# A change to a kernel

A Trainium2 kernel in raw Bass for eight cores. Each change is traced through the code before it is run; then its result is given, and at the end why.

## The inputs

From the reference program:

~~~python
D_MODEL = 1024
BATCH = 8
SEQ = 2048
DEPTH = 4
N_META = 16
EXPAND = 2
D_INNER = EXPAND * D_MODEL
POOL_WINDOWS = (2, 4, 8, 16)
N_POOL_GROUPS = len(POOL_WINDOWS)
POOL_GROUP = D_INNER // N_POOL_GROUPS
GLA_HEADS = 4
GLA_DK_TOTAL = D_INNER // 2
GLA_DK = GLA_DK_TOTAL // GLA_HEADS
GLA_DV = D_INNER // GLA_HEADS
GATE_RANK = 16
GATE_TAU = 16.0
CHUNK = 64
EPS = 1e-6
N_POOL_LAYERS = (DEPTH + 1) // 2
N_GLA_LAYERS = DEPTH // 2
GLA_IN = 2 * GLA_DK_TOTAL + 2 * D_INNER + GATE_RANK
kernel_name = "hybrid_pool_gla_meta_trunk"
def setup_inputs(seed: int = 0) -> dict:
    key = jax.random.key(seed)
    ks = jax.random.split(key, 16)
    f32 = jnp.float32
    nrm = lambda k, shape, s: jax.random.normal(k, shape, f32) * s
    return {
        "x": nrm(ks[0], (BATCH, SEQ, D_MODEL), 1.0),
        "meta": nrm(ks[1], (N_META, D_MODEL), 1.0),
        "final_norm": 1.0 + nrm(ks[2], (D_MODEL,), 0.02),
        "pool_norm": 1.0 + nrm(ks[3], (N_POOL_LAYERS, D_MODEL), 0.02),
        "pool_w_in": nrm(ks[4], (N_POOL_LAYERS, D_MODEL, 2 * D_INNER), D_MODEL ** -0.5),
        "pool_w_grp": nrm(ks[5], (N_POOL_LAYERS, N_POOL_GROUPS, POOL_GROUP, POOL_GROUP), POOL_GROUP ** -0.5),
        "pool_scale": 1.0 + nrm(ks[6], (N_POOL_LAYERS, D_INNER), 0.02),
        "pool_w_out": nrm(ks[7], (N_POOL_LAYERS, D_INNER, D_MODEL), D_INNER ** -0.5),
        "gla_norm": 1.0 + nrm(ks[8], (N_GLA_LAYERS, D_MODEL), 0.02),
        "gla_w_in": nrm(ks[9], (N_GLA_LAYERS, D_MODEL, GLA_IN), D_MODEL ** -0.5),
        "gla_w_gate2": nrm(ks[10], (N_GLA_LAYERS, GATE_RANK, GLA_DK_TOTAL), GATE_RANK ** -0.5),
        "gla_b_gate": nrm(ks[11], (N_GLA_LAYERS, GLA_DK_TOTAL), 0.1),
        "gla_head_norm": 1.0 + nrm(ks[12], (N_GLA_LAYERS, D_INNER), 0.02),
        "gla_w_out": nrm(ks[13], (N_GLA_LAYERS, D_INNER, D_MODEL), D_INNER ** -0.5),
    }
~~~

## The kernel

This version passes the check below. Parts that the changes do not touch are left out, as marked.

~~~python
from contextlib import ExitStack
import numpy as np
import concourse.bass as bass
import concourse.mybir as mybir
from concourse.bass_utils import run_bass_kernel_spmd
F32 = mybir.dt.float32
BF16 = mybir.dt.bfloat16
AF = mybir.ActivationFunctionType
ALU = mybir.AluOpType
D = 1024
SEQ = 2048
NMETA = 16
L = SEQ + NMETA
# ... lines 14 to 19 left out
BLOCKS = [(0, 144)] + [(144 + 256 * k, 256) for k in range(7)] + [(1936, 128)]
NB = len(BLOCKS)
CHUNKS = [[(0, 16), (16, 128)]] + [[(0, 128), (128, 128)]] * 7 + [[(0, 128)]]
# ... lines 23 to 29 left out
    def up(self, key, by=1):
        self.n += by
        assert key not in self.val and (self.seen is None or self.seen[key] == self.n)
        self.val[key] = self.n
        return self.sem, by
    def at(self, key):
        return self.sem, (1 if self.seen is None else self.seen[key])
# ... lines 37 to 108 left out
def program(nc, seen):
# ... lines 110 to 121 left out
    sb = lambda name, shape, dtype: E(nc.sbuf_tensor(name, shape, dtype))
    hS = sb("h", [128, 8 * L], F32)
    hB = hS[:, 0:8 * 144].rearrange("p (k n) -> p k n", k=8)
    hR = [hS[:, 8 * 144 + 1024 * i:8 * 144 + 1024 * i + 1024] for i in range(15)]
# ... lines 126 to 181 left out
    x_in = [signal("x_in%d" % b) for b in range(NB)]
# ... lines 183 to 201 left out
    hn_in = [signal("hn_in%d" % c) for c in range(2)]
# ... lines 203 to 208 left out
    def hn_ready(h, li, b):
        if b == 0:
            h.wait_ge(*hn_done.at((li, 0, 7)))
        else:
            for c in range(len(CHUNKS[b])):
                h.wait_ge(*hn_in[c].at((li, b)))
# ... lines 215 to 263 left out
    def pe(h):
# ... lines 265 to 270 left out
        def z(t, halves=(0, 1)):
            li, g, b = T[t]
            ui, s = 4 * li + g, g % 2
            c0, n = BLOCKS[b]
            pool = li % 2 == 0
            if by_token(t):
                Wz = Wt[s][2][:, :].rearrange("p (kc n) -> p kc n", kc=8)
                for c, (o, m) in enumerate(CHUNKS[b]):
                    if g == 0:
                        hn_ready(h, li, b)
                    bank(c, (sz_gated, (t, c)))
                    for kc in range(8):
                        ins = h.matmul(PS[c][:, :], lhsT=hnT[:, kc, c0 + o:c0 + o + m], rhs=Wz[:, kc, :], start=kc == 0, stop=kc == 7)
                    ins.then_inc(*z_full.up((t, c)))
                return
            for k in halves:
                if b == 0:
                    for q in ((2 * k, 2 * k + 1) if pool else range(4)):
                        h.wait_ge(*w_in[s][1 if pool else 2][q].at((ui, "z")))
                if g == 0:
                    hn_ready(h, li, b)
                bank(k, (y_gated, (t, k)) if pool else (sz_gated, (t, k)))
                pz = iview(k, n)
                for f in range(2):
                    for kc in range(8):
                        w = (Wt[s][1][:, :].rearrange("p (k kc n) -> p k kc n", k=2, kc=8)[:, k, kc, f * 128:(f + 1) * 128] if pool else
                             Wt[s][2][:, :].rearrange("p (kc n) -> p kc n", kc=8)[:, kc, (2 * k + f) * 128:(2 * k + f + 1) * 128])
                        ins = h.matmul(pz[:, f, :], lhsT=w, rhs=hnT[:, kc, c0:c0 + n], start=kc == 0, stop=kc == 7)
                ins.then_inc(*z_full.up((t, k)))
        def u(t):
            li, g, b = T[t]
            ui, s = 4 * li + g, g % 2
            c0, n = BLOCKS[b]
            Wc = Wt[s][0][:, :].rearrange("p (kc n) -> p kc n", kc=8)
            for k in range(2):
# ... lines 306 to 311 left out
                for f in range(2):
                    for kc in range(8):
                        ins = h.matmul(pu[:, f, :], lhsT=Wc[:, kc, (2 * k + f) * 128:(2 * k + f + 1) * 128], rhs=hnT[:, kc, c0:c0 + n],
                                       start=kc == 0, stop=kc == 7)
                ins.then_inc(*u_full.up((t, k)))
        def outp(t, now):
            li, g, b = T[t]
            ui, s = 4 * li + g, g % 2
            n, lo = BLOCKS[b][1], lo_of(t)
            w = n - lo
            Wo = Wt[s][2 if li % 2 == 0 else 3][:, :].rearrange("p (oc n) -> p oc n", oc=4)
            if b == 0:
                for q in range(4):
                    h.wait_ge(*(w_in[s][2][q].at((ui, "o")) if li % 2 == 0 else wo_scaled.at((ui, q))))
            if by_token(t):
                for landed in outputs_in(t):
                    h.wait_ge(*landed)
            else:
                h.wait_ge(*(f_step.at((t, "y")) if li % 2 == 0 else y_scaled.at(t)))
            for gg in range(pieces(t)):
                p = out_bank(now, gg)
                bank(p, (added, (t, gg)))
                if b > 0:
                    o = CHUNKS[b][gg // 2][0]
                    for kc in range(4):
                        ins = h.matmul(PS[p][:, :], lhsT=Y[t % 3][:, kc, o:o + 128], rhs=Wo[:, kc, 512 * (gg % 2):512 * (gg % 2) + 512], start=kc == 0, stop=kc == 3)
                    ins.then_inc(*out_full.up((t, gg)))
                    continue
                po = PS[p][:, 0:2 * w].rearrange("p (f m) -> p f m", f=2)
                for f in range(2):
                    for kc in range(4):
                        ins = h.matmul(po[:, f, :], lhsT=Wo[:, kc, (2 * gg + f) * 128:(2 * gg + f + 1) * 128], rhs=Y[t % 3][:, kc, lo:n],
                                       start=kc == 0, stop=kc == 3)
                ins.then_inc(*out_full.up((t, gg)))
        def fold(ui, mt, p):
# ... lines 347 to 349 left out
            if mt == 0:
                for q in ((2, 3) if ui == 0 else (0, 1)):
                    h.wait_ge(*w_in[1 if ui == 0 else s][2][q].at((ui, "g")))
            if mt % 4 == 0:
                for q in range(2):
                    h.wait_ge(*w_in[s][3][mt // 2 + q].at((ui, "u")))
            bank(p, (fold_out, (ui, mt)))
            for fc in range(4):
                ins = h.matmul(PS[p][:, :], lhsT=wu(s)[:, mt // 4, fc, (mt % 4) * 128:(mt % 4 + 1) * 128], rhs=wgv[:, fc, :], start=fc == 0, stop=fc == 3)
            ins.then_inc(*fold_full.up((ui, mt)))
# ... lines 360 to 365 left out
        def rank(lb, p):
            c0, n = BLOCKS[lb[1]]
# ... lines 368 to 371 left out
            for e_ in range(2):
                for q in range(4):
                    ins = h.matmul(PS[p][32 * q:32 * q + 32, 0:n], lhsT=Wglr[:, 2 * q + e_, :], rhs=hnT[:, 2 * q + e_, c0:c0 + n], start=e_ == 0, stop=e_ == 1)
            ins.then_inc(*rank_full.up(lb))
        def gates(t):
            li, g, b = T[t]
            c0, n = BLOCKS[b]
# ... lines 379 to 384 left out
            for dc in range(2):
                ins = h.matmul(pg[:, dc, :], lhsT=wg2[:, (g % 2) * 256 + dc * 128:(g % 2) * 256 + (dc + 1) * 128], rhs=glrT[:, c0:c0 + n], start=True, stop=True)
            ins.then_inc(*gate_full.up(t))
        def qk(t, which):
            li, g, b = T[t]
            ui, s = 4 * li + g, g % 2
            c0, n = BLOCKS[b]
# ... lines 392 to 401 left out
            for dc in range(2):
                for kc in range(8):
                    ins = h.matmul(pq[:, dc, :], lhsT=Wm[:, kc, dc * 128:(dc + 1) * 128], rhs=hnT[:, kc, c0:c0 + n], start=kc == 0, stop=kc == 7)
            ins.then_inc(*(k_full if which == "k" else q_full).up(t))
        def v(t, c):
            li, g, b = T[t]
            ui, s = 4 * li + g, g % 2
            c0 = BLOCKS[b][0] + CHUNKS[b][c][0]
            Wv = Wt[s][1][:, :].rearrange("p (kc n) -> p kc n", kc=8)
            if b == 0 and c == 0:
                for q in range(4):
                    h.wait_ge(*w_in[s][1][q].at((ui, "v")))
            p = (2, 4)[c]
            bank(p, (v_out, (t, c)))
            if b == 0 and c == 0:
                for e_ in range(2):
                    for q in range(4):
                        ins = h.matmul(PS[p][32 * q:32 * q + 32, :], lhsT=hnT[:, 2 * q + e_, c0:c0 + 32], rhs=Wv[:, 2 * q + e_, :], start=e_ == 0, stop=e_ == 1)
                ins.then_inc(*v_full.up((t, c)))
                return
            for kc in range(8):
                ins = h.matmul(PS[p][:, :], lhsT=hnT[:, kc, c0:c0 + 128], rhs=Wv[:, kc, :], start=kc == 0, stop=kc == 7)
            ins.then_inc(*v_full.up((t, c)))
        def att(t):
            par = t % 2
            h.wait_ge(*q_done.at(t))
            bank(3, (am_done, (t, todo(t)[-1][0])))
            for c, o, m in todo(t):
                for dc in range(2):
                    ins = h.matmul(PS[3][:, o:o + m], lhsT=keys_of(t, dc, c), rhs=qe[par][:, dc, o:o + m], start=dc == 0, stop=dc == 1)
            ins.then_inc(*att_full.up(t))
        def kv(t, c):
            li, g, b = T[t]
            if FIRST[b] + c == 16:
                return
            gc = gchunk(t, c)
            h.wait_ge(*v_out.at((t, c)))
            for dc in range(2):
                h.wait_ge(*kd_waits(t, c, dc))
                p = KV_BANK[c][dc]
                bank(p, (s_done, (t, c, dc)))
                h.matmul(PS[p][:, :], lhsT=kd[t % 2][:, dc, c, :], rhs=vb[gc % 3][:, :], start=True, stop=True).then_inc(*kv_full.up((t, c, dc)))
        def core(t, c):
            li, g, b = T[t]
            if c not in [i[0] for i in todo(t)]:
                return
            o, m = CHUNKS[b][c]
            par, gc, first = t % 2, gchunk(t, c), FIRST[b] + c == 0
            h.wait_ge(*am_done.at((t, c if b in (0, NB - 1) else 1)))
            h.wait_ge(*v_out.at((t, c)))
            if not first:
                h.wait_ge(*sb_done.at(before(t, c, 1) + (1,)))
            bank(5, (yt_done, (t, c)))
            if by_token(t):
                h.matmul(PS[5][:, :], lhsT=am[par][:, o:o + m], rhs=vb[gc % 3][:, :], start=True, stop=False)
                for dc in range(2):
                    ins = h.matmul(PS[5][:, :], lhsT=qe[par][:, dc, o:o + m], rhs=Sb[(gc + 1) % 2][dc][:, :], start=False, stop=dc == 1)
                ins.then_inc(*core_full.up((t, c)))
                return
            po = PS[5][:, 0:4 * m].rearrange("p (f m) -> p f m", f=4)
            for ec in range(4):
                ins = h.matmul(po[:, ec, :], lhsT=vb[gc % 3][:, ec * 128:(ec + 1) * 128], rhs=am[par][:, o:o + m], start=True, stop=first)
                if not first:
                    for dc in range(2):
                        ins = h.matmul(po[:, ec, :], lhsT=Sb[(gc + 1) % 2][dc][:, ec * 128:(ec + 1) * 128], rhs=qe[par][:, dc, o:o + m], start=False, stop=dc == 1)
            ins.then_inc(*core_full.up((t, c)))
        def rows(t):
            n, lo = BLOCKS[T[t][2]][1], lo_of(t)
            h.wait_ge(*os_step.at((t, len(CHUNKS[T[t][2]]) - 1, 1)))
            bank(5, (rs_step, (t, 0)))
            h.matmul(PS[5][:, lo:n], lhsT=ones[:], rhs=os_[:, lo:n], start=True, stop=True).then_inc(*row_full.up(t))
        h.wait_ge(*consts_set.at("ones"))
        for _ in range(72):
            h.matmul(PS[0][:, 0:128], lhsT=ones[:], rhs=ones[:], start=True, stop=True)
        stat((0, 0))
# ... lines 477 to 487 stand in the diff
            lb, rb = summed(t), ranked(t)
            if is_pool(t):
                if rb:
                    rank(rb, 3)
                if folds(t, 0):
                    fold(*folds(t, 0), 3)
                z(t, (0,))
                z(t, (1,))
                u(t)
                for t0 in OUT_AT.get(t, []):
                    outp(t0, t)
                if folds(t, 1):
                    fold(*folds(t, 1), 2)
                if is_gla(t + 1):
                    qk(t + 1, "k")
                    qk(t + 1, "q")
                if lb:
                    stat(lb)
            elif is_gla(t):
                z(t)
                if normed_late(t - 1):
                    rows(t - 1)
                att(t)
                v(t, 0)
                if len(CHUNKS[T[t][2]]) > 1:
                    v(t, 1)
                kv(t, 0)
                if is_gla(t + 1):
                    qk(t + 1, "k")
                if is_gla(t + 1) and T[t][2] == NB - 1:
                    qk(t + 1, "q")
                if is_gla(t + 2):
                    gates(t + 2)
                core(t, 0)
                for t0 in OUT_AT.get(t, []):
                    outp(t0, t)
                if folds(t, 0):
                    fold(*folds(t, 0), 2)
                if len(CHUNKS[T[t][2]]) > 1:
                    kv(t, 1)
                if is_gla(t + 1) and T[t][2] < NB - 1:
                    qk(t + 1, "q")
                if len(CHUNKS[T[t][2]]) > 1:
                    core(t, 1)
                if folds(t, 1):
                    fold(*folds(t, 1), 4)
                if rb:
                    rank(rb, 6)
                if lb:
                    stat(lb)
            elif t >= NT:
                for t0 in OUT_AT.get(t, []):
                    outp(t0, t)
                if lb:
                    stat(lb)
            if is_gla(t + 2) and not is_gla(t):
                gates(t + 2)
    def scalar(h):
        def sig_a(t, k):
            if k >= parts(t):
                return
            n = 256 if by_token(t) else BLOCKS[T[t][2]][1]
            h.wait_ge(*z_full.at((t, k)))
            if t > 0:
                h.wait_ge(*gate_used(t - 1, k))
# ... lines 553 to 565 left out
        def sig(t, k):
            sig_a(t, k)
            sig_b(t, k)
            sig_c(t, k)
# ... lines 570 to 583 left out
        def fold_evict(ui, mt, p):
            h.wait_ge(*fold_full.at((ui, mt)))
            h.activation(out=Wt[ui % 2][0][:, mt * 512:(mt + 1) * 512], in_=PS[p][:, :], func=AF.Copy).then_inc(*fold_out.up((ui, mt)))
        def squares(lb):
            li, b = lb
            if b > 0:
                for c, tile in tiles_in(b):
                    if li == 0:
                        h.wait_ge(*x_in[b].at(0))
                    else:
                        h.wait_ge(*added.at((TLAST(li, b), 2 * c + 1)))
                    if b == 1:
                        h.wait_ge(*stat_full.at((li, 0)))
                    elif li < 4:
                        h.wait_ge(*hn_free(hn_prev(li, b, c), c))
                    h.activation(out=hn[c][:, :], in_=tile, func=AF.Square, accum_out=nsq[:, c:c + 1]).then_inc(*nsq_done.up(lb + (c,)))
                m = len(CHUNKS[b])
                h.wait_ge(*nsq_done.at(lb + (m - 1,)))
                pb = hn_prev(li, b, 0)
                if pb:
                    h.wait_ge(*hn_row.at(pb + (len(CHUNKS[pb[1]]) - 1,)))
                h.activation(out=nrt[:, 0:m], in_=nsq[:, 0:m], func=AF.Ln, scale=1.0 / D, bias=epsc[:, 0:1]).then_inc(*nrt_step.up(lb + (0,)))
                h.wait_ge(*nrt_step.at(lb + (0,)))
                h.activation(out=nrt[:, 0:m], in_=nrt[:, 0:m], func=AF.Exp, scale=-0.5).then_inc(*nrt_step.up(lb + (1,)))
                return
            n = BLOCKS[0][1]
            hf = hnT[:, :, 0:n].bitcast(F32).rearrange("p (k a) m -> p k a m", a=2)
            if li == 0:
                h.wait_ge(*x_in[0].at(0))
            else:
                h.wait_ge(*added.at((TLAST(li, 0), 3)))
                for c in range(2):
                    h.wait_ge(*hn_free((li - 1, 8 - c), c))
            h.activation(out=sqA[:, :, 0:n], in_=hB[:, 0:4, :], func=AF.Square).then_inc(*sq_done.up(lb + (0,)))
            h.activation(out=hf, in_=hB[:, 4:8, :].rearrange("p k (a m) -> p k a m", a=2), func=AF.Square).then_inc(*sq_done.up(lb + (1,)))
# ... lines 619 to 625 left out
            h.activation(out=r, in_=r, func=AF.Ln, scale=1.0 / D, bias=epsc[:, 0:1]).then_inc(*rstd_step.up(lb + (0,)))
            h.wait_ge(*rstd_step.at(lb + (0,)))
            h.activation(out=r, in_=r, func=AF.Exp, scale=-0.5).then_inc(*rstd_step.up(lb + (1,)))
        def rank_evict(lb, p):
            c0, n = BLOCKS[lb[1]]
            h.wait_ge(*rank_full.at(lb))
            h.activation(out=glrT[:, c0:c0 + n], in_=PS[p][:, 0:n], func=AF.Copy).then_inc(*rank_out.up(lb))
        def gates1(t):
            li, g, b = T[t]
            n = BLOCKS[b][1]
            pg = iview(2, n)
            h.wait_ge(*gate_full.at(t))
            if t == 9 * 4:
                h.wait_ge(*nbias_set.at(0))
            if is_gla(t - 1):
                h.wait_ge(*scan_done.at(t - 1))
            for dc in range(2):
                i = li // 2 * 8 + g * 2 + dc
                h.activation(out=la[:, dc, 0:n], in_=pg[:, dc, :], func=AF.Exp, scale=-1.0, bias=nbias[:, i:i + 1]).then_inc(*gate_exp.up((t, dc)))
            h.wait_ge(*gate_exp.at((t, 1)))
            h.activation(out=la[:, :, 0:n], in_=la[:, :, 0:n], func=AF.Ln, bias=1.0).then_inc(*gate_ln.up(t))
        def gates2(t):
            n = BLOCKS[T[t][2]][1]
            h.wait_ge(*scan_done.at(t))
            if is_gla(t - 1):
                h.wait_ge(*k_done.at(t - 1))
            h.activation(out=Ek[:, :, 0:n], in_=Eq[:, :, 0:n], func=AF.Exp, scale=1.0 / 16).then_inc(*ek_done.up(t))
            h.activation(out=Eq[:, :, 0:n], in_=Eq[:, :, 0:n], func=AF.Exp, scale=-1.0 / 16).then_inc(*eq_done.up(t))
        def v_evict(t, c):
            h.wait_ge(*v_full.at((t, c)))
            if T[t][1:] == (0, 0) and c == 0:
                h.wait_ge(*f_step.at((t - 1, "y")))
            if before(t, c, 3):
                h.wait_ge(*core_full.at(core_near(t, c, 3)))
            h.activation(out=vb[gchunk(t, c) % 3][:, :], in_=PS[(2, 4)[c]][:, :], func=AF.Copy).then_inc(*v_out.up((t, c)))
        def square_out(t, c):
            if c not in [i[0] for i in todo(t)]:
                return
            m = CHUNKS[T[t][2]][c][1]
            h.wait_ge(*core_full.at((t, c)))
            if by_token(t):
                if normed_late(t - 1):
                    h.wait_ge(*y_scaled.at(t - 1))
                elif parts(t - 1) > c:
                    h.wait_ge(*y_in[(t - 1) % 2][c].at(t - 1))
                h.activation(out=yT[c][:, :], in_=PS[5][:, :], func=AF.Square, accum_out=ssq[:, c:c + 1]).then_inc(*o2_done.up((t, c)))
                h.wait_ge(*o2_done.at((t, c)))
                if parts(t - 1) > c and by_token(t - 1):
                    h.wait_ge(*yt_done.at((t - 1, c)))
                h.activation(out=rt[:, c:c + 1], in_=ssq[:, c:c + 1], func=AF.Ln, scale=1.0 / 512, bias=epsc[:, 0:1]).then_inc(*rt_step.up((t, c, 0)))
                h.wait_ge(*rt_step.at((t, c, 0)))
                h.activation(out=rt[:, c:c + 1], in_=rt[:, c:c + 1], func=AF.Exp, scale=-0.5).then_inc(*rt_step.up((t, c, 1)))
                return
            po = PS[5][:, 0:4 * m].rearrange("p (f m) -> p f m", f=4)
            if o2_prev(t, c):
                h.wait_ge(*os_step.at(o2_prev(t, c) + (0,)))
            h.activation(out=o2[:, :, 0:m], in_=po, func=AF.Square).then_inc(*o2_done.up((t, c)))
        def row_a(t):
            n, lo = BLOCKS[T[t][2]][1], lo_of(t)
            h.wait_ge(*row_full.at(t))
            h.activation(out=rs[:, lo:n], in_=PS[5][:, lo:n], func=AF.Ln, scale=1.0 / 512, bias=epsc[:, 0:1]).then_inc(*rs_step.up((t, 0)))
        def row_b(t):
            n, lo = BLOCKS[T[t][2]][1], lo_of(t)
            h.wait_ge(*rs_step.at((t, 0)))
            h.activation(out=rs[:, lo:n], in_=rs[:, lo:n], func=AF.Exp, scale=-0.5).then_inc(*rs_step.up((t, 1)))
        squares((0, 0))
# ... lines 692 to 709 stand in the diff
        u_evict(2, 0)
        u_evict(2, 1)
        sig(2, 0)
        sig(2, 1)
        squares((0, 4))
        for t in range(OPEN, NT + FLUSH):
            sq, lb, nb, rb = squared(t), summed(t), scaled(t), ranked(t)
            if nb:
                rstd(nb)
            if is_gla(t + 1) and not is_gla(t - 1):
                gates1(t + 1)
            if is_pool(t):
                if rb:
                    rank_evict(rb, 3)
                if folds(t, 0):
                    fold_evict(*folds(t, 0), 3)
                sig(t, 0)
                sig(t, 1)
                if lb:
                    high(lb)
                if is_gla(t + 1):
                    gates2(t + 1)
                u_evict(t, 0)
                u_evict(t, 1)
                if folds(t, 1):
                    fold_evict(*folds(t, 1), 2)
                if sq:
                    squares(sq)
            elif is_gla(t):
                sig(t, 0)
                sig_a(t, 1)
                if normed_late(t - 1):
                    row_a(t - 1)
                sig_b(t, 1)
                if normed_late(t - 1):
                    row_b(t - 1)
                sig_c(t, 1)
                v_evict(t, 0)
                if len(CHUNKS[T[t][2]]) > 1:
                    v_evict(t, 1)
                if is_gla(t + 1):
                    gates2(t + 1)
                if lb:
                    high(lb)
                if is_gla(t + 2):
                    gates1(t + 2)
                square_out(t, 0)
                if sq:
                    squares(sq)
                if folds(t, 0):
                    fold_evict(*folds(t, 0), 2)
                if len(CHUNKS[T[t][2]]) > 1:
                    square_out(t, 1)
                if folds(t, 1):
                    fold_evict(*folds(t, 1), 4)
                if rb:
                    rank_evict(rb, 6)
            elif t >= NT:
                if lb:
                    high(lb)
                if sq:
                    squares(sq)
    def vector(h):
        def gate_y(t, k):
            n = BLOCKS[T[t][2]][1]
# ... lines 775 to 778 left out
        def mean(t):
            li, g, b = T[t]
            n, w = BLOCKS[b][1], win(t)
            F = chain_out(t)
            y = Y[t % 3][:, :, 0:n]
            h.wait_ge(*chain.at((t, last_chain(t))))
            if w == 2:
                h.wait_ge(*y_gated.at((t, 1)))
                h.scalar_tensor_tensor(out=y, in0=F[:, :, 16:16 + n], scalar=0.5, in1=y, op0=ALU.mult, op1=ALU.mult).then_inc(*f_step.up((t, "y")))
                return
            if b == 0:
                if t == 0:
                    h.wait_ge(*iw_in.at(0))
                u = GROUPS[li // 2][g]
                iw = invw[:, u * 16:u * 16 + 16].unsqueeze(1).to_broadcast([128, 4, 16])
                h.tensor_tensor(out=F[:, :, 16:32], in0=F[:, :, 16:32], in1=iw, op=ALU.mult).then_inc(*f_step.up((t, "first")))
                h.wait_ge(*f_step.at((t, "first")))
            h.scalar_tensor_tensor(out=F[:, :, 16:16 + n], in0=F[:, :, 16:16 + n], scalar=1.0 / w, in1=U[t % 2][:, :, 16:16 + n],
                                   op0=ALU.mult, op1=ALU.subtract).then_inc(*f_step.up((t, "f")))
            h.wait_ge(*f_step.at((t, "f")))
            h.tensor_tensor(out=y, in0=F[:, :, 16:16 + n], in1=y, op=ALU.mult).then_inc(*f_step.up((t, "y")))
# ... lines 800 to 822 left out
        def level(lb, cs=(0, 1)):
            li, b = lb
            for c, tile in tiles_in(b):
                if c not in cs:
                    continue
                h.wait_ge(*nrt_step.at(lb + (1,)))
                if b == 1 and c == 0:
                    h.wait_ge(*grow_in.at(li))
                h.scalar_tensor_tensor(out=hn[c][:, :] if li < 4 else tile, in0=tile, scalar=nrt[:, c:c + 1], in1=grow[:, :],
                                       op0=ALU.mult, op1=ALU.mult).then_inc(*hn_row.up(lb + (c,)))
# ... lines 833 to 875 left out
                h.wait_ge(*core_full.at((t - 2, todo(t - 2)[-1][0])))
            if n == 256:
                h.tensor_tensor(out=am[t % 2][:, 0:n], in0=PS[3][:, 0:n], in1=tri[:, 0:n], op=ALU.mult).then_inc(*am_done.up((t, 1)))
            else:
                for c, o, m in todo(t):
                    h.tensor_tensor(out=am[t % 2][:, o:o + m], in0=PS[3][:, o:o + m], in1=tri4[:, :] if b == 0 and c == 0 else tri[:, 0:m], op=ALU.mult).then_inc(*am_done.up((t, c)))
        def scale_k(t):
            n = BLOCKS[T[t][2]][1]
            h.wait_ge(*k_full.at(t))
            h.wait_ge(*ek_done.at(t))
            if is_gla(t - 2) and T[t - 2][2] < NB - 1:
                for c in range(len(CHUNKS[T[t - 2][2]])):
                    for dc in range(2):
                        h.wait_ge(*kd_waits(t - 2, c, dc))
            if T[t][2] == 0:
                k4 = ke[t % 2][:, :, 128:256].rearrange("p d (r s) -> p d r s", r=4)
                h.memset(k4[:, :, :, 16:32], 0.0)
                for dc in range(2):
                    h.tensor_tensor(out=k4[:, dc, :, 0:16], in0=iview(k_bank(t), n)[:, dc, 0:16].unsqueeze(1).to_broadcast([128, 4, 16]),
                                    in1=Ek[:, dc, 0:16].unsqueeze(1).to_broadcast([128, 4, 16]), op=ALU.mult)
                h.tensor_tensor(out=ke[t % 2][:, :, 0:128], in0=iview(k_bank(t), n)[:, :, 16:144], in1=Ek[:, :, 16:144], op=ALU.mult).then_inc(*k_done.up(t))
                return
            h.tensor_tensor(out=ke[t % 2][:, :, 0:n], in0=iview(k_bank(t), n), in1=Ek[:, :, 0:n], op=ALU.mult).then_inc(*k_done.up(t))
        def scale_q(t):
            n = BLOCKS[T[t][2]][1]
            h.wait_ge(*q_full.at(t))
            h.wait_ge(*eq_done.at(t))
            h.scalar_tensor_tensor(out=qe[t % 2][:, :, 0:n], in0=iview(1, n), scalar=0.0625, in1=Eq[:, :, 0:n], op0=ALU.mult, op1=ALU.mult).then_inc(*q_done.up(t))
        def state(t, c):
            b = T[t][2]
            if FIRST[b] + c == 16:
                return
            b1 = before(t, c, 1) if FIRST[b] + c else None
            for dc in range(2):
                p = KV_BANK[c][dc]
                h.wait_ge(*kv_full.at((t, c, dc)))
                if before(t, c, 1):
                    pc = before(t, c, 1) if FIRST[T[before(t, c, 1)[0]][2]] + before(t, c, 1)[1] < 16 else before(t, c, 2)
                    h.wait_ge(*sb_done.at(pc + (dc,)))
                if b1 is None:
                    h.tensor_copy(out=S[dc][:, :], in_=PS[p][:, :]).then_inc(*s_done.up((t, c, dc)))
                else:
                    h.scalar_tensor_tensor(out=S[dc][:, :], in0=S[dc][:, :], scalar=el[b1[0] % 4][:, dc, b1[1]:b1[1] + 1], in1=PS[p][:, :],
                                           op0=ALU.mult, op1=ALU.add).then_inc(*s_done.up((t, c, dc)))
        def gate_out(t, c):
            if c not in [i[0] for i in todo(t)]:
                return
            o, m = CHUNKS[T[t][2]][c]
            if by_token(t):
                h.wait_ge(*rt_step.at((t, c, 1)))
                h.wait_ge(*sz_gated.at((t, c)))
                h.scalar_tensor_tensor(out=yT[c][:, :], in0=PS[5][:, :], scalar=rt[:, c:c + 1], in1=zt[c][:, :],
                                       op0=ALU.mult, op1=ALU.mult).then_inc(*yt_done.up((t, c)))
                return
            po = PS[5][:, 0:4 * m].rearrange("p (f m) -> p f m", f=4)
            h.wait_ge(*o2_done.at((t, c)))
            h.wait_ge(*sz_gated.at((t, 1)))
            if is_gla(t - 1):
                for landed in outputs_in(t - 1):
                    h.wait_ge(*landed)
            h.tensor_tensor(out=yt[:, :, o:o + m], in0=po, in1=Y[t % 3][:, :, o:o + m], op=ALU.mult).then_inc(*yt_done.up((t, c)))
        h.memset(ones[:], 1.0).then_inc(*consts_set.up("ones"))
        h.memset(epsc[:], EPS).then_inc(*consts_set.up("eps"))
        norm_sums(h, (0, 0))
        split_low(h, (0, 0))
        normalize((0, 0), range(8))
# ... lines 942 to 956 stand in the diff
        gate_y(2, 0)
        gate_y(2, 1)
        for t in range(OPEN, NT + FLUSH):
            lb, vb_ = scaled(t), leveled(t)
            if is_gla(t + 1):
                scan(t + 1)
            early = is_pool(t - 1) and (lag(t - 1) == 1 or is_gla(t))
            if early and not (is_pool(t) and lb):
                mean(t - 1)
            if is_pool(t):
                if lb:
                    normalize(lb, range(8))
                    if early:
                        mean(t - 1)
                if vb_:
                    level(vb_)
                gate_y(t, 0)
                gate_y(t, 1)
                adds = [(t0, gg) for t0 in OUT_AT.get(t, []) for gg in range(pieces(t0))]
                for i, (t0, gg) in enumerate(adds):
                    if i == len(adds) // 2 and is_pool(t - 1) and not early:
                        mean(t - 1)
                    add(t0, gg, out_bank(t, gg))
                if not adds and is_pool(t - 1) and not early:
                    mean(t - 1)
                if is_gla(t + 1):
                    scale_k(t + 1)
                    scale_q(t + 1)
            elif is_gla(t):
                if lb:
                    normalize(lb, range(4))
                if vb_:
                    level(vb_, (0,))
                mask(t)
                gate_sz(t, 0)
                if lb:
                    normalize(lb, range(4, 8))
                if vb_:
                    level(vb_, (1,))
                gate_sz(t, 1)
                state(t, 0)
                if is_gla(t + 1):
                    scale_k(t + 1)
                if is_gla(t + 1) and T[t][2] == NB - 1:
                    scale_q(t + 1)
                adds = [(t0, gg) for t0 in OUT_AT.get(t, []) for gg in range(pieces(t0))]
                for t0, gg in adds[:1]:
                    add(t0, gg, out_bank(t, gg))
                gate_out(t, 0)
                for t0, gg in adds[1:]:
                    add(t0, gg, out_bank(t, gg))
                if len(CHUNKS[T[t][2]]) > 1:
                    state(t, 1)
                if is_gla(t + 1) and T[t][2] < NB - 1:
                    scale_q(t + 1)
                if len(CHUNKS[T[t][2]]) > 1:
                    gate_out(t, 1)
            elif t >= NT:
                for t0 in OUT_AT.get(t, []):
                    for gg in range(pieces(t0)):
                        add(t0, gg, out_bank(t, gg))
                if vb_:
                    level(vb_)
    def TLAST(li, b):
        return 36 * (li - 1) + 27 + b
    def hn_free(lb, c):
        return hn_in[c].at(lb)
# ... lines 1024 to 1048 left out
    def pool(h):
        def wload(ui, what, q):
            s = ui % 2
            p, col = (POOL_PART if (ui // 4) % 2 == 0 else GLA_PART)[what]
            h.dma_start(out=Wt[s][p][:, 1024 * q:1024 * q + 1024],
                        in_=wpack[ui][:, col + 1024 * q:col + 1024 * q + 1024]).then_inc(*w_in[s][p][q].up((ui, what), 16))
# ... lines 1055 to 1078 left out
                if is_pool(t - 2):
                    h.wait_ge(*f_step.at((t - 2, "y")))
                if is_pool(t - 1) and chain_out(t - 1) is F:
                    h.wait_ge(*f_step.at((t - 1, "y")))
                h.tensor_tensor(out=F[:, :, 16:e_], in0=Ut[:, :, 15:e_ - 1], in1=Ut[:, :, 16:e_], op=ALU.subtract).then_inc(*chain.up((t, "d")))
                if b == 0:
                    h.wait_ge(*chain.at((t, "d")))
                    h.memset(F[:, :, 16:17], 0.0).then_inc(*chain.up((t, "d0")))
                return
            bufs = {"SA": SA, "SB": SB, "U": Ut}
            steps = {4: [("SA", "U", 14, 1), ("SB", "SA", 16, 2)],
                     8: [("SA", "U", 10, 1), ("SB", "SA", 12, 2), ("SA", "SB", 16, 4)],
                     16: [("SA", "U", 2, 1), ("SB", "SA", 4, 2), ("SA", "SB", 8, 4), ("SB", "SA", 16, 8)]}[w]
            if w == 8 and b % 2:
                bufs["SA"], bufs["SB"] = SB, SA
            for i, (dst, src, a, d) in enumerate(steps):
                if is_pool(t - 1) and i < 2 and bufs[dst] is chain_out(t - 1):
                    h.wait_ge(*f_step.at((t - 1, "y")))
                if i:
                    h.wait_ge(*chain.at((t, i - 1)))
                h.tensor_tensor(out=bufs[dst][:, :, a:e_], in0=bufs[src][:, :, a:e_], in1=bufs[src][:, :, a - d:e_ - d], op=ALU.add).then_inc(*chain.up((t, i)))
        def scale_y(t):
            n, lo = BLOCKS[T[t][2]][1], lo_of(t)
            h.wait_ge(*rs_step.at((t, 1)))
            h.wait_ge(*yt_done.at((t, todo(t)[-1][0])))
            h.tensor_tensor(out=Y[t % 3][:, :, lo:n], in0=yt[:, :, lo:n], in1=rs[:, lo:n].unsqueeze(1).to_broadcast([128, 4, n - lo]), op=ALU.mult).then_inc(*y_scaled.up(t))
        def scale_wo(t, q):
            li, g, b = T[t]
            s = g % 2
            w = Wt[s][3][:, 1024 * q:1024 * q + 1024]
            h.wait_ge(*w_in[s][3][q].at((4 * li + g, "o")))
            h.tensor_scalar(out=w, in0=w, scalar1=hnorm(li // 2, 4 * g + q), scalar2=None, op0=ALU.mult).then_inc(*wo_scaled.up((4 * li + g, q)))
        def keep_el(t):
            h.wait_ge(*eq_done.at(t))
            if is_gla(t - 4) and T[t - 4][2] < NB - 1:
                h.wait_ge(*(s_done.at((t - 3, 0, 1)) if T[t - 3][2] < NB - 1 else sb_done.at((t - 4, 1, 1))))
            for c, (o, m) in enumerate(CHUNKS[T[t][2]]):
                h.tensor_copy(out=el[t % 4][:, :, c:c + 1], in_=Eq[:, :, o + m - 1:o + m]).then_inc(*el_done.up((t, c)))
        def state(t, c):
            b = T[t][2]
            if FIRST[b] + c == 16:
                return
            if core_near(t, c, 1):
                h.wait_ge(*core_full.at(core_near(t, c, 1)))
            if c == 0:
                h.wait_ge(*el_done.at((t, len(CHUNKS[b]) - 1)))
            for dc in range(2):
                h.wait_ge(*s_done.at((t, c, dc)))
                h.tensor_scalar(out=Sb[gchunk(t, c) % 2][dc][:, :], in0=S[dc][:, :], scalar1=el[t % 4][:, dc, c:c + 1], scalar2=None,
                                op0=ALU.mult).then_inc(*sb_done.up((t, c, dc)))
        def row_sums(t, c):
            if c not in [i[0] for i in todo(t)]:
                return
            o, m = CHUNKS[T[t][2]][c]
            h.wait_ge(*o2_done.at((t, c)))
            if o2_prev(t, c):
                h.wait_ge(*os_step.at(o2_prev(t, c) + (1,)))
            h.tensor_tensor(out=o2s[:, :, 0:m], in0=o2[:, 0:2, 0:m], in1=o2[:, 2:4, 0:m], op=ALU.add).then_inc(*os_step.up((t, c, 0)))
            h.wait_ge(*os_step.at((t, c, 0)))
            h.tensor_tensor(out=os_[:, o:o + m], in0=o2s[:, 0, 0:m], in1=o2s[:, 1, 0:m], op=ALU.add).then_inc(*os_step.up((t, c, 1)))
        def load_weights(t):
            for ui, what, q in loads(t):
                if ui > 1:
                    h.wait_ge(*out_end(9 * (ui - 2) + NB - 1))
                if what == "o" and (ui // 4) % 2 == 0 or ui == 1 and what == "g":
                    h.wait_ge(*fold_full.at((ui if what == "o" else 0, 7)))
# ... lines 1145 to 1165 stand in the diff
        for t in range(OPEN):
# ... lines 1167 to 1172 stand in the diff
            if normed_late(t - 1):
                scale_y(t - 1)
            load_weights(t)
            if is_gla(t) and T[t][2] == 0:
                if t == 9 * 4:
                    h.wait_ge(*vec_in.at(0))
                for q in range(4):
                    scale_wo(t, q)
            if is_pool(t):
                halo_copy(t)
                if is_gla(t + 1):
                    keep_el(t + 1)
                if lb:
                    split_low(h, lb)
                chain_sums(t)
                if sq:
                    norm_sums(h, sq)
            elif is_gla(t):
                if lb:
                    split_low(h, lb)
                state(t, 0)
                if is_gla(t + 1):
                    keep_el(t + 1)
                if normed_late(t):
                    row_sums(t, 0)
                if sq:
                    norm_sums(h, sq)
                if len(CHUNKS[T[t][2]]) > 1:
                    state(t, 1)
                if normed_late(t):
                    row_sums(t, 1)
            if 0 <= t < NT:
                li, g, b = T[t]
                if li % 2 == 0 and (g, b) == (1, 0):
                    if li == 0:
                        h.dma_start(out=tri[:], in_=cst[:, 0:256]).then_inc(*tri_in.up(0, 16))
                        h.dma_start(out=tri4[:], in_=cst[:, 320:336]).then_inc(*tri4_in.up(0, 16))
                    else:
                        h.wait_ge(*gate_full.at(9 * 8 - 1))
                    h.dma_start(out=Wglr[:, :, :], in_=wglrp[li // 2].rearrange("p (kc n) -> p kc n", kc=8)).then_inc(*wglr_in.up(li // 2, 16))
                    for k in range(2):
                        h.dma_start(out=wg2[:, k * 256:(k + 1) * 256], in_=wg2p[li // 2][:, k * 256:(k + 1) * 256]).then_inc(*wg2_in[k].up((li + 1, k), 16))
                if li % 2 == 1 and g < 2 and b == 7:
                    h.wait_ge(*gate_full.at(t + 1))
                    h.dma_start(out=wg2[:, g * 256:(g + 1) * 256], in_=wg2p[li // 2][:, (g + 2) * 256:(g + 3) * 256]).then_inc(*wg2_in[g].up((li, g + 2), 16))
    def sync(h):
        def level_out(lb):
            li, b = lb
            for c, tile in tiles_in(b):
                h.wait_ge(*hn_row.at(lb + (c,)))
                if li < 4:
                    c0 = BLOCKS[b][0] + CHUNKS[b][c][0]
                    h.dma_start_transpose(out=hnT[:, :, c0:c0 + 128], in_=hn[c][:, :]).then_inc(*hn_in[c].up(lb, 16))
                else:
                    o0 = 8 * 128 + 1024 * (2 * (b - 1) + c)
                    h.dma_start(out=out[:, o0:o0 + 1024], in_=tile).then_inc(*stored[b].up(c, 16))
            if b == NB - 1 and li < 4:
                h.dma_start(out=grow[:], in_=growp[li + 1]).then_inc(*grow_in.up(li + 1, 16))
        h.dma_start(out=gT[:], in_=gainT[:, :]).then_inc(*consts_in.up(0, 16))
        h.dma_start(out=hS[:, 0:8 * 144], in_=x[:, 0:8 * 144]).then_inc(*x_in[0].up(0, 16))
        h.dma_start(out=grow[:], in_=growp[0]).then_inc(*grow_in.up(0, 16))
        h.dma_start(out=vec[:], in_=vecp[:, :]).then_inc(*vec_in.up(0, 16))
        h.dma_start(out=invw[:], in_=cst[:, 256:320]).then_inc(*iw_in.up(0, 16))
        level_out((0, 1))
        level_out((0, 2))
        level_out((0, 3))
        for b in range(5, NB):
            c0, n = BLOCKS[b]
            h.wait_ge(*x_in[b - 2].at(0))
            h.dma_start(out=hS[:, 8 * c0:8 * (c0 + n)], in_=x[:, 8 * c0:8 * (c0 + n)]).then_inc(*x_in[b].up(0, 16))
# ... lines 1243 to 1294 left out
def prep_inputs(x, meta, final_norm, pool_norm, pool_w_in, pool_w_grp, pool_scale, pool_w_out,
# ... lines 1296 to 1338 left out
    xs, mt = f(x), f(meta)
    xr = []
    for b in range(xs.shape[0]):
        full = np.concatenate([mt, xs[b]], axis=0)
# ... lines 1343 to 1360 left out
~~~

## The check

Each version is built for the chip and then run in the instruction-level simulator with its race detector on. The run must end, and the outputs must be finite and agree with the reference within bounds. A version can fail by a data race, a semaphore race, a deadlock, NaN or inf, wrong values, a read of memory that it has not written, or a refusal by the build. The simulator fills memory that was never written with NaN and refuses most reads of bytes that still belong to an earlier tile.

## Change 1, to the kernel above

~~~diff
--- before.py
+++ after.py
@@ -477,11 +477,11 @@
         for mt in range(8):
             fold(0, mt, mt)
         u(0)
+        z(0)
         u(1)
-        z(0)
         z(1)
+        outp(0, 2)
         u(2)
-        outp(0, 2)
         z(2)
         outp(1, 2)
         for t in range(OPEN, NT + FLUSH):
@@ -692,18 +692,16 @@
         high((0, 0))
         h.wait_ge(*consts_set.at("eps"))
         rstd((0, 0))
-        for mt in range(4):
+        for mt in range(8):
             fold_evict(0, mt, mt)
         squares((0, 1))
-        for mt in range(4, 8):
-            fold_evict(0, mt, mt)
         u_evict(0, 0)
         u_evict(0, 1)
-        squares((0, 2))
+        sig(0, 0)
+        sig(0, 1)
         u_evict(1, 0)
         u_evict(1, 1)
-        sig(0, 0)
-        sig(0, 1)
+        squares((0, 2))
         sig(1, 0)
         sig(1, 1)
         squares((0, 3))
@@ -942,15 +940,15 @@
         level((0, 1))
         h.wait_ge(*vec_in.at(0))
         h.tensor_scalar(out=nbias[:], in0=vec[:, 64:80], scalar1=-1.0, scalar2=None, op0=ALU.mult).then_inc(*nbias_set.up(0))
-        level((0, 2))
         gate_y(0, 0)
         gate_y(0, 1)
         mean(0)
+        level((0, 2))
         gate_y(1, 0)
         gate_y(1, 1)
-        mean(1)
         for gg in range(4):
             add(0, gg, out_bank(2, gg))
+        mean(1)
         level((0, 3))
         for gg in range(4):
             add(1, gg, out_bank(2, gg))
@@ -1145,21 +1143,19 @@
                 wload(ui, what, q)
         for q in range(2):
             h.dma_start(out=Wt[1][2][:, 2048 + 1024 * q:3072 + 1024 * q], in_=wpack[0][:, 1024 * q:1024 * q + 1024]).then_inc(*w_in[1][2][2 + q].up((0, "g"), 16))
-        wload(0, "u", 0)
-        wload(0, "u", 1)
-        h.dma_start(out=hS[:, 8 * 144:8 * 400], in_=x[:, 8 * 144:8 * 400]).then_inc(*x_in[1].up(0, 16))
-        wload(0, "u", 2)
-        wload(0, "u", 3)
-        wload(0, "z", 0)
-        wload(0, "z", 1)
-        h.dma_start(out=hS[:, 8 * 400:8 * 656], in_=x[:, 8 * 400:8 * 656]).then_inc(*x_in[2].up(0, 16))
-        wload(0, "z", 2)
-        wload(0, "z", 3)
+        def xload(b):
+            c0, n = BLOCKS[b]
+            h.dma_start(out=hS[:, 8 * c0:8 * (c0 + n)], in_=x[:, 8 * c0:8 * (c0 + n)]).then_inc(*x_in[b].up(0, 16))
+        for q in range(4):
+            wload(0, "u", q)
+        xload(1)
+        for q in range(4):
+            wload(0, "z", q)
+        for c in range(2):
+            h.wait_ge(*hn_in[c].at((0, 1)))
+        xload(2)
         for q in range(4):
             wload(0, "o", q)
-        for b in range(3, 5):
-            c0, n = BLOCKS[b]
-            h.dma_start(out=hS[:, 8 * c0:8 * (c0 + n)], in_=x[:, 8 * c0:8 * (c0 + n)]).then_inc(*x_in[b].up(0, 16))
         h.memset(seg[:], 1.0).then_inc(*seg_set.up(1))
         h.wait_ge(*seg_set.at(1))
         h.memset(seg[:, :].rearrange("p (s m) -> p s m", s=4)[:, :, 0:1], 0.0).then_inc(*seg_set.up(0))
@@ -1167,6 +1163,11 @@
             load_weights(t)
             halo_copy(t)
             chain_sums(t)
+            if t == 0:
+                for c in range(2):
+                    h.wait_ge(*hn_in[c].at((0, 2)))
+                xload(3)
+                xload(4)
         for t in range(OPEN, NT + FLUSH):
             sq, lb = squared(t), summed(t)
             sq = sq if sq and sq[1] == 0 else None
~~~

### Trace

1. The diff, hunk by hunk.
 - PE opening: order becomes u(0), z(0), u(1), z(1), outp(0,2), u(2), z(2), outp(1,2). It touches the z banks 0 and 1, the u banks, `out_bank(2, gg)`, `u_full`, `z_full` and `out_full`.
 - Scalar opening: all eight `fold_evict` come before `squares((0, 1))`; `sig(0, *)` moves before `u_evict(1, *)`; `squares((0, 2))` moves after it.
 - Vector opening: `level((0, 2))` moves after `mean(0)`, and `mean(1)` moves after the four `add(0, ...)`.
 - Pool loads: u quarters, x block 1, z quarters, a new wait on `hn_in` at (0,1), x block 2, o quarters.
 - Pool opening loop: after `chain_sums(0)` comes a wait on `hn_in` at (0,2), then x blocks 3 and 4.

2. PE, z(0) ahead of u(1). Could z(0) overwrite fold results in banks 0 and 1? z calls `bank(k, (y_gated, (t, k)))` before each group. The folds took their banks by `bank(p, (fold_out, (ui, mt)))`, with p = mt. The body of `bank` is left out. Its uses name the release of each new occupant, and the calls are traced in PE order, so moving z(0) moves its place in that chain too. z(0) also waits for `w_in[s][1][q]` at (0,"z") and, since g is 0, `hn_ready`, which for b = 0 is `hn_done.at((li, 0, 7))`. Its operands do not rely on u(1) having run.

3. PE, z(1) and outp(0,2). z(1) needs y_gated of (0,k) for its banks. Vector runs `gate_y(0, *)` after `level((0, 1))` and the bias op, with no wait there for anything of block 2. outp(0,2) waits for `f_step.at((t, "y"))` with t = 0, which is `mean(0)`, and for the four o quarters. If its banks were last held by u(1), the release is `u_evict(1, *)`; if by z(1), it is `gate_y(1, *)`. Neither waits for outp(0). If u(2) reuses an out bank it waits for `added` of (0,gg), and the adds stand on Vector before `mean(1)` and `level((0, 3))`.

4. Scalar, first half. `squares((0, 1))` waits for `x_in[1]`, and for b = 1 for `stat_full.at((li, 0))`. The eight folds ahead of it need only the fold loads, their u quarters and their banks. The fold's u quarters are issued by Pool before `xload(1)` and before the new wait. Thus eight evictions first delay this square but do not depend on it. Do the swaps change the values that waits expect? Fold, u, sig and nrt keys are each incremented in the same relative order: `nrt_step` still goes (0,1), (0,2), (0,3), two at a time.

5. Scalar, second half. Question: does a cycle run through `squares((0, 2))`, now behind `u_evict(1, *)`? It waits for `x_in[2]`. That DMA stands behind Pool's waits on `hn_in` at (0,1). Those increments come from `level_out((0, 1))` on SP, after `hn_row` from `level((0, 1))`, after `nrt_step` from `squares((0, 1))`, all earlier in their streams. u(1) needs hn_in (0,1), which is x block 1 only. So u(1) runs, `u_evict(1)` runs, x block 2 arrives, and the square goes on. `sig(0)` ahead of `u_evict(1)` needs z(0), which precedes u(1) on PE, so it does not depend on block 1 at all. `sig(1)` waits for `gate_used(0, k)`, presumably the Vector gate of t = 0; its definition is left out, but the operands of `gate_y(0)` need only block 0.

6. Buffers of the norms. `squares((0, 2))` overwrites `hn[c]`. Its branch `elif li < 4` waits for `hn_free(hn_prev(li, b, c), c)`, which is `hn_in[c].at(lb)`: the transpose has read the buffer. `nrt` is guarded by the wait on `hn_row` of the previous block, and the Ln that read `nsq` was already waited for through `nrt_step.at(lb + (0,))`. These waits travel with the moved calls.

7. Vector. `mean(0)` waits for `chain` of t = 0. Pool makes it after the new hn_in (0,1) wait, the o loads, the seg memsets, `load_weights(0)` and `halo_copy(0)`. The printed start of `load_weights` shows waits only for ui > 1, for pool "o" parts, or for ui = 1 "g", and the last is `fold_full` at (0,7), early on PE. An "o" wait on a fold of the main loop would already have blocked the passing order, since there too outp(0,2) needs chain 0. `iw_in` is loaded by SP before its first `level_out`.

8. Is there a loop between `level((0, 2))` and Pool's second wait? The wait on hn_in (0,2) comes after `chain_sums(0)`, so `mean(0)` can finish. Then `level((0, 2))` needs `squares((0, 2))`, which step 5 reached with x block 2 already issued. SP transposes, hn_in (0,2) arrives, and Pool issues x blocks 3 and 4. Had `level((0, 2))` needed block 3 there would be a ring; it reads `tiles_in(2)` only.

9. `mean(1)` after the adds. add(0) needs outp(0,2), which precedes u(2). `mean(1)` needs chain 1, from Pool's t = 1 trip after the second wait. outp(1,2) needs f_step (1,"y") and comes after z(2). z(2) waits for hn_in (0,2) and y_gated (1,k); Vector runs `gate_y(1)` before the adds. `level((0, 3))` then needs `squares((0, 3))`: x block 3 and hn_in (0,2), both given. `u_evict(2, *)` follows that square and holds back only later work. The order closes without returning to itself.

10. Semaphores of the new waits. `hn_in[c]` rises by 16 per transpose. Could the wait for 16 be met by block 2's DMA, or the wait for 32 by block 3's? The Trainium skill says that two DMAs in flight sharing a semaphore can satisfy a wait early. Here the (0,2) transpose reads data from `squares((0, 2))` and `level((0, 2))`, and that square first waits for hn_in (0,1) in full. Block 3 waits likewise on (0,2). Only one increment set per semaphore is in flight at these points.

11. x loads. `xload(b)` writes `hS[:, 8 * c0:8 * (c0 + n)]`: b = 1 gives 8·144 to 8·400, b = 2 gives 8·400 to 8·656, equal to the removed literals. Blocks 3 and 4 are each loaded once, and SP's loop starts at b = 5 after `x_in[b - 2]`, so `x_in[3]` and `x_in[4]` still gate blocks 6 and below. Readers `squares` wait on `x_in[b]`. The operands are ordinary DMA slices.

12. The lines of `u_evict`, `halo_copy` and `bank` are left out, so a hidden ordering that relied on the old sequence cannot be excluded. Nothing printed shows one. The riskiest new access is the late load of x blocks 2 to 4 behind two Pool waits. It is closed against a hang by `level((0, 2))` standing after `mean(0)` and by Pool's wait standing after `chain_sums(0)`; against early reads it is closed by `h.wait_ge(*x_in[b].at(0))`. The forecast is a pass.

Verdict before the run: it passes the check (chance of passing: 87 in 100).

### Result

The version passed the check. It also gave the right result on a Trainium2 chip.

## Why change 1 passed

A near version deadlocked:

~~~text
DeadlockException: Deadlock detected!
simulate(): machine quiescent with 5 timeline(s) still parked — deadlock:
  Core 0: SP waits for DVE, DVE waits for PL, PL waits for SP.
  Core 0: SP is stuck at I-29290 (EventSemaphore, just before kernel.py:1225): hn_row (Sem224) is 2 and must be >= 3. DVE I-22215 (TensorScalarPtr, kernel.py:829) would add 1, but comes 4 instructions after I-22211, where DVE is stuck; 72 more instructions would add to it.
[cut]
~~~

From that version to this one:

~~~diff
--- before.py
+++ after.py
@@ -1157,8 +1157,4 @@
         for q in range(4):
             wload(0, "o", q)
-        for c in range(2):
-            h.wait_ge(*hn_in[c].at((0, 2)))
-        xload(3)
-        xload(4)
         h.memset(seg[:], 1.0).then_inc(*seg_set.up(1))
         h.wait_ge(*seg_set.at(1))
@@ -1168,4 +1164,9 @@
             halo_copy(t)
             chain_sums(t)
+            if t == 0:
+                for c in range(2):
+                    h.wait_ge(*hn_in[c].at((0, 2)))
+                xload(3)
+                xload(4)
         for t in range(OPEN, NT + FLUSH):
             sq, lb = squared(t), summed(t)
~~~

The easiest place to break was Pool's second wait, `h.wait_ge(*hn_in[c].at((0, 2)))`. It is met by SP's transposes of block 2, which wait for `hn_row` from `level((0, 2))`. This change puts that call behind `mean(0)` on Vector, and `mean(0)` waits for `chain.at((t, last_chain(t)))`, which Pool's `chain_sums(0)` raises. Pool must therefore run `chain_sums(0)` before that wait. In this version the wait stands under `if t == 0:` after `chain_sums(t)`, so the ring is open.

The near version had the wait ahead of the seg memsets and the opening loop. Its message gives the ring: SP waits for DVE, DVE for PL, PL for SP. `hn_row` is 2, the two increments of `level((0, 1))`, and must reach 3, the first of `level((0, 2))`. I-22215, the TensorScalarPtr that would add 1, comes 4 instructions after I-22211, where DVE is stuck. The instructions from there up to it are those of `mean(0)` and the `nrt_step` wait of `level((0, 2))`; of their waits only `chain` is met by Pool, so DVE is stuck at the `chain` wait of `mean(0)`.

Moving the wait, with `xload(3)` and `xload(4)` still behind it, is the only difference between the two versions. The rule comes from the code and the message: a queue that issues in order must produce what a wait transitively needs before it reaches that wait.

The trace in hindsight. The forecast was right; step 8 decided it.

Step 12 is false in "closed against a hang by `level((0, 2))` standing after `mean(0)`". That position creates the dependence on `chain`; only Pool's wait standing after `chain_sums(0)` opens the ring.

Step 11 is false in "still gate blocks 6 and below": `x_in[b - 2]` with b from 5 makes `x_in[3]` and `x_in[4]` gate blocks 5 and 6 directly, 7 and 8 through them, and none below 5.

Step 5 is false in "so it does not depend on block 1 at all". The operands of `sig(0)` do not, but on Scalar's in-order queue it stands behind `squares((0, 1))`, which waits for `x_in[1]`. No ring follows, since `xload(1)` is issued ahead of Pool's new waits.

Steps 2, 3, 5, 6, 7, 9, 10 and 12 lean on bodies left out in whole or in part: `bank`, `out_bank`, `gate_used`, `halo_copy`, `chain_sums`, `hn_prev`, `u_evict`. The pass settles those doubts for the simulator, and the chip run gave the right result.

To carry over. When a DMA load is delayed behind a wait on an in-order queue, follow the awaited semaphore back through every engine. Check that nothing on that path needs an instruction standing later on the same queue, especially where the change also moves the producer behind another wait.
